# A change to a kernel

A Trainium2 kernel in raw Bass. Each change is traced through the code before it is run; then its result is given, and at the end why.

## The inputs

From the reference program:

~~~python
D_MODEL = 1024
BATCH = 1
SEQ = 512
DEPTH = 1
GRID_W = 64
CTX_LEN = 256
DA_HEADS = 4
DA_HEAD_DIM = 64
DA_V_DIM = 2 * DA_HEAD_DIM
DA_WIDTH = DA_HEADS * DA_V_DIM
HG_HEADS = 4
HG_HEAD_DIM = 128
HG_WIDTH = HG_HEADS * HG_HEAD_DIM
MIX_WIDTH = DA_WIDTH + HG_WIDTH
IN_WIDTH = 3 * DA_WIDTH + 5 * HG_WIDTH
SPLITS = (DA_WIDTH, 2 * DA_WIDTH, 3 * DA_WIDTH, 3 * DA_WIDTH + HG_WIDTH,
          3 * DA_WIDTH + 2 * HG_WIDTH, 3 * DA_WIDTH + 3 * HG_WIDTH, 3 * DA_WIDTH + 4 * HG_WIDTH)
CTX_KV_END = 3 * DA_WIDTH + 3 * HG_WIDTH
CTX_SPLITS = (DA_WIDTH, 2 * DA_WIDTH, 2 * DA_WIDTH + HG_WIDTH, 2 * DA_WIDTH + 2 * HG_WIDTH)
CHUNK = 64
Q_BLOCK = 128
N_EXPERTS = 16
CAPACITY_FACTOR = 2
EXPERT_FF = 1024
ROPE_THETA = 10000.0
NORM_EPS = 1e-6
N_MIXERS = 3
N_LAYERS_A = len(range(0, DEPTH, N_MIXERS))
N_LAYERS_B = len(range(1, DEPTH, N_MIXERS))
N_LAYERS_C = len(range(2, DEPTH, N_MIXERS))
RMS_EPS = 1e-6
D_FF = 4 * D_MODEL
CONV_W = 4
GDN_DK = 128
GDN_DV = 128
def setup_inputs(seed=0):
    out = dict(first_inputs(seed))
    for name, value in second_inputs(seed + 1).items():
        if name != "x":
            out[name + "_2"] = value
    return out
def setup_inputs(seed=0):
    import zlib
    import numpy as np
    out = dict(_drawn_inputs(seed))
    spreads = {}
    factors = {'norm_post_ffn': 3.047,
     'norm_mix_g_2': 3.326,
     'norm_mlp_g_2': 11.962,
     'gdn_o_norm_g_2': 18.12,
     'final_norm_g_2': 7.689}
    for name, (base, spread) in spreads.items():
        noise = np.random.default_rng([zlib.crc32(name.encode()), seed]).standard_normal(out[name].shape)
        drawn = base * np.exp(spread * noise) if base else spread * noise
        out[name] = jnp.asarray(drawn.astype(out[name].dtype))
    for name, factor in factors.items():
        out[name] = (out[name] * factor).astype(out[name].dtype)
    return out
~~~

## The kernel

This version passes the check below. Parts that the changes do not touch are left out, as marked.

~~~python
import math
import numpy as np
import concourse.bass as bass
import concourse.mybir as mybir
F32 = mybir.dt.float32
F32R = mybir.dt.float32r
# ... lines 7 to 12 stand in the diff
KD = D // P
T = 512
TC = 256
TT = T // P
CT = TC // P
TA = T + TC
AT = TA // P
COLS = 512
# ... lines 21 to 32 left out
KB = 1024
# ... lines 34 to 40 left out
def shape_constants():
    i = np.arange(P)
    ident = np.eye(P, dtype=np.float32)
# ... lines 44 to 49 left out
    upto = (i[:, None] <= i[None, :]).astype(np.float32)
    after = (i[:, None] > i[None, :]).astype(np.float32)
# ... lines 52 to 59 left out
    table = np.concatenate([ident, rot, upto, after, np.cos(ang), np.sin(ang), slot, slot_col], axis=1)
# ... lines 61 to 76 left out
def allocate(nc):
# ... lines 78 to 83 left out
    m.ident = m.table[:, 0:P]
    m.rot = m.table[:, P:2 * P]
    m.upto = m.table[:, 2 * P:3 * P]
    m.after = m.table[:, 3 * P:4 * P]
# ... lines 88 to 115 left out
    def arena(name, shape, kb, dtype=F32):
        size = int(np.prod(shape[1:])) * (1 if dtype == U8 else 4)
        assert kb * KB + size <= 122 * KB + 0, name
        return place(name, shape, work + int(kb * KB), dtype)
# ... lines 120 to 123 left out
    m.arena, m.scratch, m.small = arena, scratch, small
    m.bank = nc.alloc_psum_tensor("bank", [P, 8, COLS], F32)
    return m
def slab_source(I, s):
    def cut(w, n, r=0):
# ... lines 129 to 131 left out
    if s < S_REST:
        return cut(I["w_in"][0], IN_ORDER[s - S_IN])
    if s < S_OUT:
        return I["w_ada"][0, P * (s - S_REST):P * (s - S_REST + 1), 2 * D:6 * D]
    if s < S_EXP:
        return cut(I["w_out"][0], s - S_OUT)
# ... lines 138 to 141 left out
    if s < S_GOUT:
        return cut(I["gdn_w_in_2"][0], s - S_GIN)
    if s < S_MLP:
        return cut(I["gdn_w_out_2"][0], s - S_GOUT)
    r, n = divmod(s - S_MLP, 4)
    return cut(I["mlp_w1_2"][0], 2 * r + n) if n < 2 else cut(I["mlp_w2_2"][0], n - 2, r)
# ... lines 148 to 161 left out
def stream(eng, m, I, first, last, freed=None):
# ... lines 163 to 178 left out
        mm = pe.matmul(out, x, y, start=(start and i == 0), stop=(stop and i == 2))
    return mm
def chain(eng, sem):
    count = [0]
    def link(ins):
        count[0] += 1
        ins.then_inc(sem, 1)
        eng.wait_ge(sem, count[0])
    return link
def modulation(nc, m, I):
# ... lines 189 to 198 left out
    bank = m.bank
# ... lines 200 to 217 left out
    with nc.Block() as block:
# ... lines 219 to 242 left out
        def _(pe):
            def turn(k):
# ... lines 245 to 248 left out
                for t in range(AT):
# ... lines 250 to 252 left out
                    mm = pe.transpose(o, xn[:, t, k * P:(k + 1) * P], m.ident)
# ... lines 254 to 256 left out
            pe.transpose(bank[:, 0, 0:V_ROWS], rows[:, :], m.ident[0:V_ROWS, 0:V_ROWS])
            pe.transpose(bank[:, 0, V_CONV:V_ALL], conv_rows[:, :], m.ident[0:CONV_W * 24, 0:CONV_W * 24]).then_inc(vecs_turned, 1)
# ... lines 259 to 271 left out
            for j in range(4):
                mm = pe.transpose(bank[:, 2, j * P:(j + 1) * P], staged[:, j * P:(j + 1) * P], m.ident)
# ... lines 274 to 290 left out
        def _(dve):
            link = chain(dve, dve_step)
# ... lines 293 to 301 left out
            link(dve.reciprocal(rstd[:, :], sd[:, :]))
# ... lines 303 to 311 left out
            bias = m.vecs[:, V_BADA:V_BADA + 16].rearrange("p (g j) -> p g j", j=4).unsqueeze(3).to_broadcast([P, 4, 4, 2])
            link(dve.tensor_tensor(m.mod[:, 0:16, :].rearrange("p (g j) s -> p g j s", j=4), cols, bias, ALU.add))
            g = m.vecs[:, V_PREMIX:V_PREMIX + KD].unsqueeze(2).to_broadcast([P, KD, 2])
            dve.scalar_tensor_tensor(out=m.a1[:, :, :], in0=m.mod[:, 8:16, :], scalar=1.0, in1=g,
                                     op0=ALU.add, op1=ALU.mult)
def project_in(nc, m, I):
    bank = m.bank
# ... lines 319 to 321 left out
    NB = len(bufs)
# ... lines 323 to 347 left out
    lat, ctx = slice(TC, TA), slice(0, TC)
# ... lines 349 to 388 left out
    with nc.Block() as block:
# ... lines 390 to 396 left out
        def _(pe):
# ... lines 398 to 403 left out
            for q, (s, i, by_rows, made) in enumerate(quarters):
                pe.wait_ge(w_lo, q + 1)
                hi, lo = [shaped(b, by_rows) for b in bufs[q % NB]]
                for u in made:
# ... lines 408 to 412 left out
                    if by_rows:
# ... lines 414 to 416 left out
                        for k in range(2):
                            tok = slice(t0, t0 + P)
# ... lines 419 to 439 left out
        def _(act):
            def leading(q):
# ... lines 442 to 448 left out
                if q >= NB:
                    act.wait_ge(*used(q - NB))
                if q == 12:
                    act.wait_ge(masks_cast, 1)
                act.activation(shaped(bufs[q % NB][0], by_rows), slab_part(m, s, i, by_rows), ACT.Copy).then_inc(w_hi, 1)
# ... lines 454 to 462 left out
            for q in range(NQ):
# ... lines 464 to 469 left out
                if q + NB < NQ:
                    leading(q + NB)
# ... lines 472 to 483 left out
        def _(dve):
            def rest(q):
                s, i, by_rows, _ = quarters[q]
                dve.wait_ge(w_hi, q + 1)
                hi, lo = [shaped(b, by_rows) for b in bufs[q % NB]]
                dve.tensor_tensor(lo, slab_part(m, s, i, by_rows), hi, ALU.subtract).then_inc(w_lo, 1)
# ... lines 490 to 497 left out
            def sum_lambdas():
# ... lines 499 to 503 left out
                dve.tensor_tensor(diff[:, :], m.vecs[:, V_LB:V_LB + 8], m.vecs[:, V_LB + 8:V_LB + 16], ALU.subtract).then_inc(diff_ready, 1)
            def bounds():
                dve.wait_ge(lam_exp, 1)
                dve.tensor_tensor(m.neg_lam[:, :], le[:, 3:4], le[:, 2:3], ALU.subtract).then_inc(lam_step, 1)
# ... lines 508 to 517 left out
            for k in range(KD):
# ... lines 519 to 521 left out
                dve.tensor_tensor(h[1][:, k, lat], m.hT[:, k, lat], h[0][:, k, lat], ALU.subtract).then_inc(h_lo, 1)
                dve.wait_ge(c_hi, k + 1)
                dve.tensor_tensor(h[1][:, k, ctx], m.hT[:, k, ctx], h[0][:, k, ctx], ALU.subtract).then_inc(c_lo, 1)
                if k in (1, 3):
                    rest(k // 2)
            for q in range(NQ):
# ... lines 528 to 531 left out
                if q + NB < NQ:
                    rest(q + NB)
# ... lines 534 to 549 left out
    bank, q, k, v, out = m.bank, m.proj["qT"], m.proj["kT"], m.proj["v"], m.mix_da
# ... lines 551 to 673 left out
def recurrence(nc, m, I):
    bank, q, hv = m.bank, m.proj["hqT"], m.proj["hv"]
    z = (m.proj["zf"], m.proj["zb"])
    kl, qr, S = m.kl, m.qr, m.states
    nL = len(LEVELS)
    H = HEADS
    B = P // 2
# ... lines 681 to 707 left out
    def cut(h):
        return slice(h * P, (h + 1) * P)
    def pair(l):
        b = 2 * (l % 3)
        return bank[:, b:b + 2, :].rearrange("p a n -> p (a n)").rearrange("p (u n) -> p u n", n=B)
# ... lines 713 to 720 left out
    with nc.Block() as block:
# ... lines 722 to 738 left out
        def _(dve):
# ... lines 740 to 746 left out
            def grow_query(d, l, L):
# ... lines 748 to 751 left out
                dve.tensor_tensor(rows, rows, far.to_broadcast([P, H, far.shape[2], L]), ALU.mult).then_inc(q_side[d], 1)
            def grow_key(d, l, L):
# ... lines 754 to 758 left out
                dve.tensor_tensor(rows, rows, far.to_broadcast([P, far.shape[1], L]), ALU.mult).then_inc(k_side[d], 1)
            def read(l):
# ... lines 761 to 763 left out
                mask = m.near_masks[:, l, :].unsqueeze(1).to_broadcast([P, H * TT, B])
                dve.copy_predicated(near[:, :, :], mask, pair(l)).then_inc(read_out, 1)
# ... lines 766 to 785 left out
            for n, (d, j) in enumerate(gains):
# ... lines 787 to 794 left out
                for h in range(H):
                    at = h * AT + orders[d][j]
                    ins = dve.scalar_tensor_tensor(out=S[d][:, j, cut(h)], in0=S[d][:, j - 1, cut(h)], scalar=total(d, nL)[:, at:at + 1],
                                                   in1=bank[:, b, cut(h)], op0=ALU.mult, op1=ALU.add)
                ins.then_inc(state[d], 1)
# ... lines 800 to 864 left out
        def _(act):
# ... lines 866 to 873 left out
            for d in range(2):
                qh, kh = sides[d]
                act.wait_ge(product[d], nL)
                act.activation(m.scores[kh * B:(kh + 1) * B, :, :].rearrange("p h (c n) -> p (h c) n", n=P)[:, :, qh * B:(qh + 1) * B],
                               pair(cross)[kh * B:(kh + 1) * B], ACT.Copy).then_inc(cross_out, 1)
# ... lines 879 to 889 left out
    bank = m.bank
# ... lines 891 to 958 left out
def split_steps(m, tag, turned, parts):
    bank = m.bank
# ... lines 961 to 970 left out
    def dve_lo(dve, t):
        for i in range(2):
            dve.wait_ge(n.hi_out, 2 * t + i + 1)
            dve.tensor_tensor(place(parts[1], t, i), source(t, i), place(parts[0], t, i), ALU.subtract).then_inc(n.lo_out, 1)
# ... lines 975 to 979 left out
        mm = product3(pe, m.bank[:, u, cols], (w[0][:, k, :], w[1][:, k, :]), (h[0][:, k, cols], h[1][:, k, cols]),
                      k == 0, k == KD - 1)
    return mm
def mix_and_project(nc, m, I):
    bank, hv, hg, da = m.bank, m.proj["hv"], m.proj["hg"], m.mix_da
    sq = m.arena("mix_square", [P, 2, COLS], 24)
# ... lines 986 to 1025 left out
    with nc.Block() as block:
# ... lines 1027 to 1051 left out
        def _(pe):
# ... lines 1053 to 1092 left out
            for c in range(TT):
                lat = slice(c * P, (c + 1) * P)
                for h in range(HEADS):
                    cut = slice(h * P, (h + 1) * P)
# ... lines 1097 to 1134 left out
        def _(act):
# ... lines 1136 to 1147 left out
            def take(t):
# ... lines 1149 to 1151 left out
                for k in range(4):
                    ins = act.activation(m.h2T[:, k, t * P:(t + 1) * P], bank[:, 2 * t, k * P:(k + 1) * P], ACT.Identity,
                                         scale=m.a2[:, k:k + 1], bias=m.mod[:, 16 + k, 0:1])
                ins.then_inc(h_act, 1)
# ... lines 1156 to 1160 left out
            for c in range(TT + 1):
                if c < TT:
# ... lines 1163 to 1165 left out
                    act.activation(sq[:, c % 2, :], bank[:, c, :], ACT.Square).then_inc(squared, 1)
# ... lines 1167 to 1191 left out
        def _(dve):
            def rest(half, g):
                dve.wait_ge(w_hi_out, 2 * half + g + 1)
                dve.scalar_tensor_tensor(out=weight_lo(half)[:, 4 * g:4 * g + 4, :], in0=weight(half, g), scalar=m.mix_w[:, 4 * g:4 * g + 1],
                                         in1=w_hi[:, half, 4 * g:4 * g + 4, :], op0=ALU.mult, op1=ALU.subtract).then_inc(w_lo_out, 1)
            def mix_rest(t):
                for i in range(2):
                    dve.wait_ge(mix_hi, 2 * t + i + 1)
                    dve.tensor_tensor(a_lo[:, t % 2, 4 * i:4 * i + 4, :], turned_half(t, i), m.mixT[:, 4 * i:4 * i + 4, t * P:(t + 1) * P],
                                      ALU.subtract).then_inc(mix_lo, 1)
            def take(t):
                dve.wait_ge(n.turned, 2 * t + 2)
                for k in range(4, KD):
                    ins = dve.tensor_scalar(m.h2T[:, k, t * P:(t + 1) * P], bank[:, 2 * t + 1, (k - 4) * P:(k - 3) * P],
                                            m.a2[:, k:k + 1], m.mod[:, 16 + k, 0:1], ALU.mult, ALU.add)
                ins.then_inc(h_dve, 1)
            dve.tensor_copy(sel, m.ident.rearrange("p (g n) -> p g n", g=4)[:, :, 0:1].to_broadcast([P, 4, P])).then_inc(sel_ready, 1)
            dve.wait_ge(weights_in, 32)
            dve.tensor_scalar(m.mix_w[:, 0:HEADS], w[:, 0:1].to_broadcast([P, HEADS]), 1.0 - LAMBDA_INIT, None, ALU.mult).then_inc(mix_w_ready, 1)
            dve.tensor_copy(m.mix_w[:, HEADS:2 * HEADS], w[:, 1:2].to_broadcast([P, HEADS])).then_inc(mix_w_ready, 1)
# ... lines 1212 to 1215 left out
            dve.tensor_tensor(both, both, rstd[:, TT, :].unsqueeze(2).to_broadcast([P, TT * HEADS, P]), ALU.mult).then_inc(da_scaled, 1)
            for c in range(TT + 1):
                if c < TT:
                    dve.wait_ge(squared, c + 1)
                    dve.tensor_reduce(ss[:, c, :], heads(sq[:, c % 2, :]), AX.X, ALU.add).then_inc(summed, 1)
# ... lines 1221 to 1234 left out
            dve.tensor_reduce(fold[:, :], m.ident.rearrange("p (g n) -> p n g", g=4)[:, 0:EXPERTS, :], AX.X, ALU.add).then_inc(fold_ready, 1)
# ... lines 1236 to 1258 left out
def route(nc, m, I):
    bank = m.bank
# ... lines 1261 to 1278 left out
    with nc.Block() as block:
# ... lines 1280 to 1300 left out
        def _(dve):
            link = chain(dve, step)
# ... lines 1303 to 1305 left out
            dve.tensor_tensor(lg[:, :, :], raw, st[:, 0, :].unsqueeze(2).to_broadcast([P, TT, E]), ALU.subtract).then_inc(logit_less, 1)
# ... lines 1307 to 1309 left out
            dve.tensor_tensor(aff[:, :, :], ex[:, :, :], st[:, 2, :].unsqueeze(2).to_broadcast([P, TT, E]), ALU.mult).then_inc(aff_ready, 1)
            dve.wait_ge(aff_turned, 1)
            link(dve.tensor_copy(left[:, :], bank[0:E, 1, :]))
            for _ in range(CAP // 8):
                link(dve.max(top[:, :], left[:, :]))
                link(dve.match_replace(left[:, :], top[:, :], left[:, :], -1.0))
            link(dve.tensor_scalar(chosen[:, :], left[:, :], 0.0, None, ALU.is_lt))
            link(dve.tensor_tensor_scan(place[:, :], ones[:, :], chosen[:, :], 0.0, ALU.mult, ALU.add))
# ... lines 1318 to 1320 left out
def output_norms(m, done):
    bank, x, xn = m.bank, m.x, m.xn3
# ... lines 1323 to 1337 left out
    early = slice(0, T // 2)
    roots_in = m.sem("root_table_in")
    def sums(pe, t):
        for half in range(2):
            pe.matmul(bank[:, 2 * t + half, :], m.ident, m.moe[:, t, half * COLS:(half + 1) * COLS], start=True, stop=False)
    def leading(act, q):
        act.activation(shaped(m.gdn_ahead[q][0], False), slab_part(m, S_GIN, q, False), ACT.Copy).then_inc(w_hi, 1)
    def rest(dve, q):
        hi, lo = [shaped(b, False) for b in m.gdn_ahead[q]]
        dve.wait_ge(w_hi, q + 1)
        dve.tensor_tensor(lo, slab_part(m, S_GIN, q, False), hi, ALU.subtract).then_inc(w_lo, 1)
# ... lines 1349 to 1358 left out
    def tensor(pe):
        for t in range(TT):
            if t >= TT // 2:
                pe.wait_ge(done[1], 2 * EXPERTS)
                sums(pe, t)
            for half in range(2):
                cols = slice(half * COLS, (half + 1) * COLS)
                for part in range(2):
                    pe.wait_ge(done[part], 2 * EXPERTS)
# ... lines 1368 to 1424 left out
def experts(nc, m, I):
    bank = m.bank
    H = CAP
# ... lines 1428 to 1459 left out
    with nc.Block() as block:
# ... lines 1461 to 1468 left out
        def _(pe):
            def gather(i):
# ... lines 1471 to 1478 left out
                for t in range(TT):
                    pe.transpose(bank[:, 2, t * P:(t + 1) * P], m.onehot[:, t, :], m.ident)
# ... lines 1481 to 1494 left out
            def turn_hidden(e):
                pe.wait_ge(hid_ready, e + 1)
                for c in range(4):
                    mm = pe.transpose(bank[:, 6, c * P:(c + 1) * P], hid[:, c * P:(c + 1) * P], m.ident)
# ... lines 1499 to 1550 left out
        def _(act):
            def take_in(i):
                act.wait_ge(gathered, i + 1)
                for k in range(4):
                    ins = act.activation(xin[:, k, :], bank[:, 0, k * P:(k + 1) * P], ACT.Identity,
                                         scale=m.a2[:, k:k + 1], bias=m.mod[:, 16 + k, 0:1])
                ins.then_inc(xin_a, 1)
# ... lines 1558 to 1589 left out
        def _(dve):
            def mark(i):
                if i:
                    dve.wait_ge(onehot_used, i)
                dve.tensor_tensor(m.onehot[:, :, :].rearrange("p t (e c) -> p t e c", c=H),
                                  m.slot.unsqueeze(1).unsqueeze(1).to_broadcast([P, TT, 2, H]),
                                  m.posT[:, :, 2 * i:2 * i + 2].unsqueeze(3).to_broadcast([P, TT, 2, H]),
                                  ALU.is_equal).then_inc(onehot_ready, 1)
            def take_in(i):
                dve.wait_ge(gathered, i + 1)
                for k in range(4, KD):
                    ins = dve.tensor_scalar(xin[:, k, :], bank[:, 1, (k - 4) * P:(k - 3) * P], m.a2[:, k:k + 1],
                                            m.mod[:, 16 + k, 0:1], ALU.mult, ALU.add)
                ins.then_inc(xin_v, 1)
# ... lines 1604 to 1617 left out
            for e in range(EXPERTS + 1):
# ... lines 1619 to 1635 left out
                if e:
                    i, r = divmod(e - 1, 2)
                    for half in range(2):
                        dst = slice(r * H, (r + 1) * H), slice(half * COLS, (half + 1) * COLS)
                        dve.wait_ge(y_hi, 2 * (e - 1) + half + 1)
                        dve.tensor_tensor(m.y[1][dst], bank[half * H:(half + 1) * H, 7, :], m.y[0][dst], ALU.subtract).then_inc(y_lo, 1)
            tail.vector(dve)
def gdn_project(nc, m, I):
    bank = m.bank
# ... lines 1645 to 1647 left out
    NB = len(bufs)
    late = slice(T // 2, T)
# ... lines 1650 to 1668 left out
    with nc.Block() as block:
# ... lines 1670 to 1679 left out
        def _(pe):
# ... lines 1681 to 1691 left out
            for q in range(AHEAD, QKV):
                hi, lo = [shaped(b, False) for b in bufs[q % NB]]
# ... lines 1694 to 1698 left out
                for k in range(KD):
                    mm = product3(pe, bank[:, q % 8, :], (hi[:, k, :], lo[:, k, :]), both(k, slice(0, T)), k == 0, k == KD - 1)
# ... lines 1701 to 1708 left out
            for q in range(QKV, NQ):
                n, i = divmod(q - QKV, 4)
                hi, lo = [shaped(b, True) for b in bufs[q % NB]]
                pe.wait_ge(w_lo, q + 1 - AHEAD)
                for t in range(TT):
                    if i == 0:
                        pe.wait_ge(conv, 4 * (QKV - 8 + 4 * n + t + 1))
                    for k in range(2):
                        mm = product3(pe, bank[:, 4 * n + t, :], both(2 * i + k, slice(t * P, (t + 1) * P)),
# ... lines 1718 to 1723 left out
        def _(dve):
            def rest(q):
                by_rows = q >= QKV
                dve.wait_ge(w_hi, q + 1 - AHEAD)
                hi, lo = [shaped(b, by_rows) for b in bufs[q % NB]]
                dve.tensor_tensor(lo, slab_part(m, S_GIN + q // 4, q % 4, by_rows), hi, ALU.subtract).then_inc(w_lo, 1)
            dve.tensor_reduce(fold[:, :], m.ident.rearrange("p (g n) -> p n g", g=4)[:, 0:2 * GH, :], AX.X, ALU.add).then_inc(fold_ready, 1)
            rest(AHEAD)
            rest(AHEAD + 1)
            for u in range(QKV):
                x, a = bank[:, u % 8, :], acc[:, u % 2, :]
                if u == AHEAD + 2:
                    dve.wait_ge(rates_out, 1)
                    dve.wait_ge(rb_in, 32)
                    dve.tensor_tensor(tm[:, 0], m.rates[:, :, 0:GH], rb[:, 1, :].unsqueeze(1).to_broadcast([P, TT, GH]), ALU.add).then_inc(softplus, 1)
# ... lines 1739 to 1742 left out
                if u == AHEAD + 5:
# ... lines 1744 to 1749 left out
                    dve.tensor_tensor(m.g[:, :, :], tm[:, 0], rb[:, 0, :].unsqueeze(1).to_broadcast([P, TT, GH]), ALU.mult)
# ... lines 1751 to 1756 left out
                for d in range(1, CONV_W):
# ... lines 1758 to 1760 left out
                    if d == 1 and u + NB >= AHEAD + NB:
                        rest(u + NB)
            for q in range(QKV + NB, NQ):
                rest(q)
        @block.scalar
        def _(act):
            def leading(q):
                slab_wait(act, m, S_GIN + q // 4)
                if q >= AHEAD + NB:
                    act.wait_ge(used, q - NB + 1)
                act.activation(shaped(bufs[q % NB][0], q >= QKV), slab_part(m, S_GIN + q // 4, q % 4, q >= QKV),
# ... lines 1772 to 1775 left out
            for u in range(QKV):
                if u + NB >= AHEAD + NB:
                    leading(u + NB)
# ... lines 1779 to 1797 left out
            for q in range(QKV + NB, NQ):
# ... lines 1799 to 1812 left out
def gdn_pairs(nc, m, I):
    bank = m.bank
    B = P // 2
    NP = TT * 2
    gm = m.arena("g_after", [P, 2, COLS], 112)
    sq = m.arena("gdn_square", [P, 2, COLS], 116)
# ... lines 1819 to 1825 left out
    ee = m.scratch("pair_decay", [P, 2, COLS], 24)
# ... lines 1827 to 1841 left out
    turned = m.sem("gdn_turned")
    squared, k_out, v_out, summed, rooted = [m.sem(f"gdn_{n}") for n in ("squared", "k_out", "v_out", "sums", "rooted")]
    g_sums, g_exp = m.sem("g_sums"), m.sem("g_exp")
    gm_ready = m.sem("g_after_ready")
    d_ready = m.sem("pair_sums")
    dots_ready = m.sem("pair_dots")
# ... lines 1848 to 1857 stand in the diff
        hh, c = divmod(p, TT)
        return hh, c, 2 * c + hh, slice(4 * hh, 4 * hh + 4)
    def tokens(t, h):
        return t[:, :, h * P:(h + 1) * P]
    def unit_bank(n):
        return bank[:, 6 + n % 2, :].rearrange("p (t x) -> p t x", t=TT)
    with nc.Block() as block:
        @block.gpsimd
        def _(pool):
            def after_of(p):
                hh, c, b, hs = pair(p)
                if p >= 2:
# ... lines 1870 to 1890 stand in the diff
                kind, h = flat[n]
                if n >= 2:
                    prior = flat[n - 2][0]
                    if prior in (K, Q):
                        pe.wait_ge(squared, count((K, Q), n - 1))
                    if prior == K:
# ... lines 1897 to 1901 left out
                if kind == G:
                    for t in range(TT):
                        for i, tri in enumerate((m.upto, m.after, m.ones[:, :])):
# ... lines 1905 to 1908 left out
                for t in range(TT):
                    mm = pe.transpose(unit_bank(n)[:, t, :], m.qkvT[:, first_row[kind] + h, t * P:(t + 1) * P], m.ident)
                mm.then_inc(turned, 1)
            for n in range(place(1)):
                turn(n)
            for p in range(NP):
                hh, c, b, hs = pair(p)
                o = 2 * (p % 2)
# ... lines 1917 to 1927 stand in the diff
                    pe.matmul(bank[:, 4, h * P:(h + 1) * P], k, k, start=True, stop=True)
                    mm = pe.matmul(bank[:, 5, h * P:(h + 1) * P], k, q, start=True, stop=True)
                mm.then_inc(dots_ready, 1)
                pe.wait_ge(e_ready, p + 1)
                for h in range(4):
                    mm = pe.transpose(bank[:, o + 1, h * P:(h + 1) * P], ee[:, p % 2, h * P:(h + 1) * P], m.ident)
# ... lines 1934 to 1937 left out
        def _(act):
            def take(n):
# ... lines 1940 to 1951 left out
                act.activation(sq[:, u % 2, :], bank[:, 6 + n % 2, :], ACT.Square).then_inc(squared, 1)
# ... lines 1953 to 1956 left out
            for p in range(NP):
                o = 2 * (p % 2)
                act.wait_ge(d_ready, p + 1)
                if p >= 2:
                    act.wait_ge(done, p - 1)
                act.activation(ee[:, p % 2, :], bank[:, o, :], ACT.Exp).then_inc(e_ready, 1)
                for n in ahead(p):
# ... lines 1964 to 1970 stand in the diff
                if p == 2:
                    act.wait_ge(summed, GH)
                    act.activation(length[:, :, :], ss[:, 0], ACT.Sqrt, bias=m.eps[:, :]).then_inc(rooted, 1)
        @block.vector
        def _(dve):
            link = chain(dve, step)
            def take(n):
# ... lines 1978 to 1980 left out
                if kind == V:
                    dve.wait_ge(turned, count((K, Q, V), n + 1))
                    dve.tensor_tensor(tokens(m.vtok, h), unit_bank(n),
                                      beta_len[:, :, h:h + 1].to_broadcast([P, TT, P]), ALU.mult).then_inc(v_out, 1)
# ... lines 1985 to 1987 left out
                dve.tensor_reduce(ss[:, 0 if kind == K else 1, :, h:h + 1], sq[:, u % 2, :].rearrange("p (t x) -> p t x", t=TT),
                                  AX.X, ALU.add).then_inc(summed, 1)
            def neg_beta(hh):
                hs = slice(4 * hh, 4 * hh + 4)
                dve.wait_ge(summed, 4 * hh + 4)
                link(dve.tensor_scalar(per_sq[:, :, hs], ss[:, 0, :, hs], EPS, None, ALU.add))
# ... lines 1994 to 1999 stand in the diff
            for n in range(place(1)):
                take(n)
            neg_beta(0)
            for p in range(NP):
                hh, c, b, hs = pair(p)
                o = 2 * (p % 2)
                if p == 4:
                    dve.wait_ge(rooted, 1)
                    link(dve.reciprocal(inverse[:, :, :], length[:, :, :]))
                    link(dve.tensor_tensor(beta_len[:, :, :], m.beta[:, :, :], inverse[:, :, :], ALU.mult))
                for n in ahead(p):
                    take(n)
# ... lines 2012 to 2023 stand in the diff
                for n in behind(p):
                    take(n)
            dve.wait_ge(summed, 2 * GH)
            dve.tensor_scalar(m.q_eps[:, :, :], ss[:, 1], EPS, P * P * EPS, ALU.add, ALU.mult)
            dve.wait_ge(g_exp, 1)
            dve.wait_ge(beta_ready, 2)
            dve.tensor_tensor(m.neg_beta_decay[:, :, :], m.neg_beta[:, :, :], m.decays[:, 0], ALU.mult)
def gdn_inverse(nc, m, I):
    bank = m.bank
    B = P // 2
# ... lines 2034 to 2038 left out
    masks = m.arena("inv_masks", [P, len(LEVELS), B], 120.5, U8)
    ident, upper = m.inv_ident, m.inv_upper
    lower = m.scratch("inv_lower", [P, TT, G, 2, B], 24)
    negA = m.negA.rearrange("p (c s) h n -> p c (s h) n", c=TT)
    invT = m.invT.rearrange("p (c s) h n -> p c (s h) n", c=TT)
    last = len(LEVELS) - 1
# ... lines 2045 to 2051 stand in the diff
    lower_ready, lower_out = m.sem("inv_lower_ready"), m.sem("inv_lower_out")
    def half(d):
        return slice(d * B, (d + 1) * B)
    def x_bank(r, d):
        return bank[:, 2 * (r % 2) + d, 0:G * B].rearrange("p (g n) -> p g n", g=G)
    def delta_base(r):
        return 2 if r < TT and r % 2 else 4
    def delta_bank(r, s):
        return bank[:, delta_base(r) + s, 0:G * B].rearrange("p (g n) -> p g n", g=G)
    with nc.Block() as block:
        @block.sync
        def _(sp):
            sp.dma_start(w[:, :], I["gdn_o_norm_g_2"].partition_broadcast(P)).then_inc(w_in, 16)
        @block.gpsimd
        def _(pool):
# ... lines 2067 to 2074 stand in the diff
            for t in range(TT):
                pool.wait_ge(sig, t + 1)
                pool.tensor_tensor(m.gate[:, t, :], m.gate[:, t, :], sg[:, :], ALU.mult).then_inc(gated, 1)
                pool.wait_ge(gated, t + 1)
                heads = m.gate[:, t, :].rearrange("p (h n) -> p h n", n=P)
                pool.tensor_tensor(heads, heads, w[:, :].unsqueeze(1).to_broadcast([P, GH, P]), ALU.mult)
        @block.tensor
        def _(pe):
            def level0(c):
                if c >= 2:
                    pe.wait_ge(merged, c - 1)
                for h in range(GH):
                    for d in range(2):
                        mm = pe.matmul(delta_bank(c, h % 2)[half(d), h // 2, :], negA[half(d), c, h, half(d)], ident[half(d), :],
                                       start=True, stop=True)
                mm.then_inc(delta, 1)
            def first(r):
# ... lines 2092 to 2095 left out
                for g in range(G):
                    for d in range(2) if l < last else (1,):
                        for s in range(2):
                            cols = half(d) if l < last else half(0)
                            mm = pe.matmul(x_bank(r, d)[half(s), g, :], negA[half(d), c, 2 * g + s, cols], upper[half(d), c, g, s, :],
# ... lines 2101 to 2113 left out
            def turn(r):
# ... lines 2115 to 2118 left out
                for g in range(G):
                    mm = pe.transpose(bank[:, 6 + r % 2, g * P:(g + 1) * P], upper[:, c, g].rearrange("p s n -> p (s n)"), m.ident)
# ... lines 2121 to 2172 left out
        def _(dve):
            dve.wait_ge(masks_set, 2)
            for r, (l, c) in enumerate(rounds):
                dve.wait_ge(delta, r + 1)
                if l < last:
                    if r >= TT:
                        dve.wait_ge(lower_ready, r - TT + 1)
                    dve.copy_predicated(upper[:, c].rearrange("p g s n -> p s g n"),
                                        masks[:, l].unsqueeze(1).unsqueeze(1).to_broadcast([P, 2, G, B]),
# ... lines 2182 to 2185 left out
def gdn_scan(nc, m, I):
    bank = m.bank
    NB = TT * 2
    S = m.arena("gdn_state", [P, 2, COLS], 112)
# ... lines 2190 to 2196 left out
    def cut(h):
        return slice(h * P, (h + 1) * P)
    with nc.Block() as block:
        @block.tensor
        def _(pe):
            for c in range(TT):
                tok = slice(c * P, (c + 1) * P)
                for g in range(2 if c else 0):
                    pe.wait_ge(s_ready, 2 * (c - 1) + g + 1)
                    for h in range(4):
                        mm = pe.matmul(bank[:, g, cut(h)], m.qkvT[:, GH + 4 * g + h, tok], S[:, g, cut(h)], start=True, stop=True)
                    mm.then_inc(ks_ready, 1)
                for g in range(2 if c else 0):
                    if c >= 2:
                        pe.wait_ge(oi_ready, 2 * (c - 2) + g + 1)
                    for h in range(4):
                        mm = pe.matmul(bank[:, 2 + g, cut(h)], m.qkvT[:, 4 * g + h, tok], S[:, g, cut(h)], start=True, stop=True)
                    mm.then_inc(qs_ready, 1)
                for g in range(2):
# ... lines 2216 to 2218 left out
                    for h in range(4):
                        mm = pe.matmul(bank[:, 4 + g, cut(h)], m.invT[:, n, h, :], m.vtok[:, c, cut(4 * g + h)], start=True, stop=True)
                    mm.then_inc(new_ready, 1)
                for g in range(2):
                    n = 2 * c + g
                    pe.wait_ge(late_ready, n + 1)
                    for h in range(4):
                        mm = pe.matmul(bank[:, g, cut(h)], m.ktok[:, c, cut(4 * g + h)], late[:, g, cut(h)], start=True, stop=True)
                    mm.then_inc(ds_ready, 1)
                for g in range(2):
# ... lines 2229 to 2232 left out
                    for h in range(4):
                        mm = pe.matmul(bank[:, 6 + g, cut(h)], m.qkT[:, n, h, :], new[:, g, cut(h)], start=True, stop=True)
                    mm.then_inc(o_ready, 1)
        @block.scalar
        def _(act):
            act.activation(unused[:, :], m.eps[:, :], ACT.Sqrt)
            for c in range(TT):
# ... lines 2240 to 2250 left out
                for g in range(2 if c else 0):
# ... lines 2252 to 2254 left out
                    for h in range(4):
                        ins = act.activation(oi[:, g, cut(h)], bank[:, 2 + g, cut(h)], ACT.Copy,
                                             scale=m.decays[:, 0, c, 4 * g + h:4 * g + h + 1])
                    ins.then_inc(oi_ready, 1)
# ... lines 2259 to 2261 left out
        def _(dve):
            for c in range(TT):
                for g in range(2 if c else 0):
                    dve.wait_ge(ks_ready, 2 * (c - 1) + g + 1)
                    for h in range(4):
                        v = m.vtok[:, c, cut(4 * g + h)]
                        ins = dve.scalar_tensor_tensor(out=v, in0=bank[:, g, cut(h)],
                                                       scalar=m.neg_beta_decay[:, c, 4 * g + h:4 * g + h + 1], in1=v,
                                                       op0=ALU.mult, op1=ALU.add)
                    ins.then_inc(r_ready, 1)
                if c:
                    gate.dve_sum(dve, c - 1)
                for g in range(2):
                    n = 2 * c + g
                    dve.wait_ge(new_ready, n + 1)
                    dve.tensor_tensor(late[:, g, :].rearrange("p (h n) -> p h n", h=4),
                                      bank[:, 4 + g, :].rearrange("p (h n) -> p h n", h=4),
                                      m.decays[:, 1, c, 4 * g:4 * g + 4].unsqueeze(2).to_broadcast([P, 4, P]),
                                      ALU.mult).then_inc(late_ready, 1)
                for g in range(2):
# ... lines 2282 to 2285 left out
                    elif c < TT - 1:
                        dve.wait_ge(qs_ready, n - 1)
                        dve.wait_ge(s_ready, n - 1)
                        for h in range(4):
                            ins = dve.scalar_tensor_tensor(out=S[:, g, cut(h)], in0=S[:, g, cut(h)],
                                                           scalar=m.decays[:, 2, c, 4 * g + h:4 * g + h + 1],
                                                           in1=bank[:, g, cut(h)], op0=ALU.mult, op1=ALU.add)
                        ins.then_inc(s_ready, 1)
# ... lines 2294 to 2307 left out
def gate_steps(m):
    o, gate = m.vtok, m.gate
    sq = m.small("gdn_o_square", [P, D], 4 * KB)
# ... lines 2311 to 2314 left out
    n.squared, n.added, n.summed, n.rooted, n.inverse, n.scaled, n.done = [
        m.sem(f"gdn_gate_{s}") for s in ("squared", "added", "summed", "rooted", "inverse", "scaled", "done")]
    def heads(v):
        return v.rearrange("p (h n) -> p h n", n=P)
    def act_square(act, t):
        if t:
            act.wait_ge(n.added, t)
        act.activation(sq[:, :], o[:, t, :], ACT.Square).then_inc(n.squared, 1)
    def dve_sum(dve, t):
        dve.wait_ge(n.squared, t + 1)
        dve.tensor_reduce(ss[:, t, :], heads(sq[:, :]), AX.X, ALU.add).then_inc(n.added, 1)
# ... lines 2326 to 2333 left out
    def act_scale(act, t):
        act.wait_ge(n.inverse, t + 1)
        for h in range(GH):
            cut = slice(h * P, (h + 1) * P)
            ins = act.activation(o[:, t, cut], o[:, t, cut], ACT.Copy, scale=rstd[:, t, h:h + 1])
        ins.then_inc(n.scaled, 1)
    def dve_gate(dve, t):
        dve.wait_ge(n.scaled, t + 1)
        dve.tensor_tensor(o[:, t, :], o[:, t, :], gate[:, t, :], ALU.mult).then_inc(n.done, 1)
# ... lines 2343 to 2345 left out
def gdn_project_out(nc, m, I):
    bank = m.bank
# ... lines 2348 to 2356 left out
    early = slice(0, T // 2)
    gate = m.gate_steps
    o_turned, o_act, o_dve = m.sem("og_turned"), m.sem("og_by_act"), m.sem("og_by_dve")
    with nc.Block() as block:
# ... lines 2361 to 2368 left out
        def _(pe):
# ... lines 2370 to 2373 left out
            def turn_gated(t):
                pe.wait_ge(gate.done, t + 1)
                for k in range(KD):
                    mm = pe.transpose(bank[:, 2 * t + k // 4, (k % 4) * P:(k % 4 + 1) * P], m.vtok[:, t, k * P:(k + 1) * P], m.ident)
# ... lines 2378 to 2422 left out
        def _(dve):
# ... lines 2424 to 2435 left out
            for t in range(TT):
                if t:
                    h.dve_lo(dve, t - 1)
                if t == 1:
                    take(3)
                    for q in range(AHEAD):
                        hi, lo = [shaped(b, False) for b in m.mlp_bufs[q]]
                        dve.wait_ge(w_hi, q + 1)
                        dve.tensor_tensor(lo, slab_part(m, S_MLP, q, False), hi, ALU.subtract).then_inc(w_lo, 1)
# ... lines 2445 to 2447 left out
def mlp(nc, m, I, out):
    bank, x = m.bank, m.x
# ... lines 2450 to 2453 left out
    NB = len(bufs)
    r = m.arena("mlp_relu", [P, 2, T], 112)
    sq = m.arena("mlp_relu2", [P, 2, T], 116)
# ... lines 2457 to 2467 left out
    done, stored = m.sem("final_done"), m.sem("y_stored")
    y = out[0].rearrange("(t p) d -> p t d", p=P)
    def ups(q):
        return sum(n is None for _, _, _, n in quarters[:q])
    with nc.Block() as block:
        @block.sync
        def _(sp):
# ... lines 2475 to 2477 left out
            for t in range(TT):
                sp.wait_ge(done, t + 1)
# ... lines 2480 to 2482 left out
        def _(pe):
            for u in range(AHEAD):
                ahead_product(pe, m, u, [shaped(b, False) for b in bufs[u]], h_parts, slice(T // 2, T)).then_inc(used, 1)
            for q, (s, i, g, n) in list(enumerate(quarters))[AHEAD:]:
                pe.wait_ge(w_lo, q + 1 - AHEAD)
                hi, lo = [shaped(b, n is not None) for b in bufs[q % NB]]
# ... lines 2489 to 2495 left out
                else:
                    pe.wait_ge(up_lo, 8 * g + 2 * i + 2)
                    for t in range(TT):
                        if i == 0 and 2 * g + n:
                            pe.wait_ge(added, (2 * g + n - 1) * TT + t + 1)
                        for k in range(2):
                            tok = slice(t * P, (t + 1) * P)
# ... lines 2503 to 2506 left out
        def _(act):
            def leading(q):
                s, i, _, n = quarters[q]
                slab_wait(act, m, s)
                act.wait_ge(used, q - NB + 1)
                act.activation(shaped(bufs[q % NB][0], n is not None), slab_part(m, s, i, n is not None), ACT.Copy).then_inc(w_hi, 1)
            for q, (s, i, g, n) in enumerate(quarters):
# ... lines 2514 to 2519 left out
                if q + NB < NQ:
                    leading(q + NB)
                if n is None:
                    act.wait_ge(squared, u + 1)
                    act.activation(up[0][:, u % KD, :], sq[:, u % 2, :], ACT.Copy).then_inc(up_hi, 1)
# ... lines 2525 to 2534 left out
        def _(pool):
            for u in range(GROUPS * KD):
# ... lines 2537 to 2539 left out
                pool.tensor_tensor(sq[:, u % 2, :], r[:, u % 2, :], r[:, u % 2, :], ALU.mult).then_inc(squared, 1)
        @block.vector
        def _(dve):
            def rest(q):
                s, i, _, n = quarters[q]
                dve.wait_ge(w_hi, q + 1 - AHEAD)
                hi, lo = [shaped(b, n is not None) for b in bufs[q % NB]]
                dve.tensor_tensor(lo, slab_part(m, s, i, n is not None), hi, ALU.subtract).then_inc(w_lo, 1)
            for q, (s, i, g, n) in enumerate(quarters):
                if n is None:
                    u = ups(q)
                    dve.wait_ge(up_hi, u + 1)
                    dve.tensor_tensor(up[1][:, u % KD, :], sq[:, u % 2, :], up[0][:, u % KD, :], ALU.subtract).then_inc(up_lo, 1)
# ... lines 2553 to 2557 left out
                if q + NB < NQ:
                    rest(q + NB)
            dve.wait_ge(w_in, 16)
            for t in range(TT):
# ... lines 2562 to 2564 left out
                dve.scalar_tensor_tensor(out=x[:, t, :], in0=x[:, t, :], scalar=st[:, 2, t:t + 1], in1=w[:, :],
                                         op0=ALU.mult, op1=ALU.mult).then_inc(done, 1)
# ... lines 2567 to 2576 left out
        mm = pe.matmul(m.bank[q:q + 32, b + g // 4, :], m.silu_c[:, k, :], w[:, g * COLS:(g + 1) * COLS],
                       start=(k == first), stop=(k == last), skip_group_check=True)
# ... lines 2579 to 2586 left out
def build(nc, I, out, stop=None, dump=None):
# ... lines 2588 to 2618 left out
    NB = 2 * TT
# ... lines 2620 to 2624 left out
    m.qkT = m.arena("gdn_qkT", [P, NB, 4, P], 32)
    m.invT = m.arena("gdn_invT", [P, NB, 4, P], 80)
    m.negA = m.scratch("gdn_negA", [P, NB, 4, P], 0)
# ... lines 2628 to 2630 left out
    m.neg_beta = m.small("neg_beta", [P, TT, GH], 384)
# ... lines 2632 to 2638 left out
    def sem(name):
        held.append(nc.alloc_semaphore(name))
        return held[-1]
    m.sem = sem
# ... lines 2643 to 2668 left out
    I = {name: nc.dram_tensor(name, a.shape, mybir.dt.from_np(a.dtype), kind="ExternalInput").ap()
         for name, a in arrays.items()}
# ... lines 2671 to 2674 left out
~~~

## The check

Each version is built for the chip and then run in the instruction-level simulator with its race detector on. The run must end, and the outputs must be finite and agree with the reference within bounds. A version can fail by a data race, a semaphore race, a deadlock, NaN or inf, wrong values, a read of memory that it has not written, or a refusal by the build. The simulator fills memory that was never written with NaN and refuses most reads of bytes that still belong to an earlier tile.

## Change 1, to the kernel above

~~~diff
--- before.py
+++ after.py
@@ -7,6 +7,8 @@
 U8 = mybir.dt.uint8
 ALU = mybir.AluOpType
 ACT = mybir.ActivationFunctionType
+BF16 = mybir.dt.bfloat16
+FLOOR = -32768.0
 AX = mybir.AxisListType
 P = 128
 D = 1024
@@ -1848,10 +1850,11 @@
     dots_read = m.sem("pair_dots_read")
     e_ready, e_turned, eT_ready = m.sem("pair_exp"), m.sem("pair_exp_turned"), m.sem("pair_expT")
     beta_ready = m.sem("neg_beta_ready")
-    nb_ready = m.sem("pair_neg_beta")
+    unit = m.arena("unit_narrow", [P, P], 121.25, BF16)
+    beyond = m.arena("beyond_narrow", [P, P], 121.5, BF16)
+    floor_ready = m.sem("pair_floor_ready")
     step = m.sem("pair_step")
     done = m.sem("pair_done")
-    masked = m.sem("pair_masked")
     def heads(v):
         return v.rearrange("p (h n) -> p h n", h=4)
     def pair(p):
@@ -1870,21 +1873,10 @@
                     pool.wait_ge(d_ready, p - 1)
                 pool.tensor_tensor(heads(gm[:, p % 2, :]), m.after.unsqueeze(1).to_broadcast([P, 4, P]),
                                    m.g[:, c, hs].unsqueeze(2).to_broadcast([P, 4, P]), ALU.mult).then_inc(gm_ready, 1)
-            def mask(p):
-                b = pair(p)[2]
-                pool.wait_ge(dots_read, 2 * p + 2)
-                pool.tensor_tensor(m.qkT[:, b], m.qkT[:, b], m.upto.unsqueeze(1).to_broadcast([P, 4, P]), ALU.mult).then_inc(masked, 1)
             after_of(0)
             after_of(1)
-            for p in range(NP):
-                hh, c, b, hs = pair(p)
-                pool.wait_ge(beta_ready, hh + 1)
-                pool.tensor_tensor(m.negA[:, b], m.after.unsqueeze(1).to_broadcast([P, 4, P]),
-                                   m.neg_beta[:, c, hs].unsqueeze(2).to_broadcast([P, 4, P]), ALU.mult).then_inc(nb_ready, 1)
-                if p + 2 < NP:
-                    after_of(p + 2)
-                if p:
-                    mask(p - 1)
+            for p in range(NP - 2):
+                after_of(p + 2)
         @block.tensor
         def _(pe):
             def turn(n):
@@ -1917,11 +1909,17 @@
                 pe.wait_ge(gm_ready, p + 1)
                 if p >= 2:
                     pe.wait_ge(e_ready, p - 1)
-                pe.matmul(bank[:, o, :], m.upto, gm[:, p % 2, :], start=True, stop=True).then_inc(d_ready, 1)
+                pe.matmul(bank[:, o, :], m.upto, gm[:, p % 2, :], start=True, stop=False)
+                if p == 0:
+                    pe.wait_ge(floor_ready, 1)
+                for h in range(4):
+                    mm = pe.matmul(bank[:, o, h * P:(h + 1) * P], unit[:, :], beyond[:, :], start=False, stop=(h == 3))
+                mm.then_inc(d_ready, 1)
                 for n in ahead(p):
                     turn(n)
                 if p:
-                    pe.wait_ge(dots_read, 2 * p)
+                    pe.wait_ge(done, p)
+                    pe.wait_ge(dots_read, p)
                 for h in range(4):
                     q = m.qkvT[:, 4 * hh + h, c * P:(c + 1) * P]
                     k = m.qkvT[:, GH + 4 * hh + h, c * P:(c + 1) * P]
@@ -1964,7 +1962,7 @@
                     take(n)
                 act.wait_ge(e_turned, p + 1)
                 if p >= 2:
-                    act.wait_ge(dots_read, 2 * p - 2)
+                    act.wait_ge(dots_read, p - 1)
                 act.activation(eT[:, p % 2, :], bank[:, o + 1, :], ACT.Copy).then_inc(eT_ready, 1)
                 for n in behind(p):
                     take(n)
@@ -1994,6 +1992,10 @@
                 link(dve.reciprocal(per_sq[:, :, hs], per_sq[:, :, hs]))
                 dve.scalar_tensor_tensor(out=m.neg_beta[:, :, hs], in0=per_sq[:, :, hs], scalar=-1.0, in1=m.beta[:, :, hs],
                                          op0=ALU.mult, op1=ALU.mult).then_inc(beta_ready, 1)
+            dve.tensor_copy(unit[:, :], m.ident)
+            link(dve.tensor_tensor(beyond[:, :], m.upto, m.ident, ALU.subtract))
+            dve.tensor_scalar(beyond[:, :], beyond[:, :], FLOOR, None, ALU.mult).then_inc(floor_ready, 1)
+            dve.wait_ge(floor_ready, 1)
             link(dve.tensor_tensor(m.inv_ident[:, :], m.ident[:, 0:B], m.ident[:, B:P], ALU.add))
             dve.tensor_copy(m.inv_upper.rearrange("p c g s n -> p (c g s) n"),
                             m.inv_ident[:, :].unsqueeze(1).to_broadcast([P, TT * GH, B]))
@@ -2012,12 +2014,13 @@
                 if p == 1:
                     neg_beta(1)
                 dve.wait_ge(dots_ready, p + 1)
-                dve.wait_ge(nb_ready, p + 1)
-                neg = m.negA[:, b].rearrange("p h n -> p (h n)")
-                dve.tensor_tensor(neg, neg, bank[:, 4, :], ALU.mult).then_inc(dots_read, 1)
                 dve.wait_ge(e_ready, p + 1)
-                dve.wait_ge(dots_read, 2 * p + 1)
-                dve.tensor_tensor(neg, neg, ee[:, p % 2, :], ALU.mult).then_inc(done, 1)
+                dve.wait_ge(beta_ready, hh + 1)
+                for h in range(4):
+                    cut = slice(h * P, (h + 1) * P)
+                    ins = dve.scalar_tensor_tensor(out=m.negA[:, b, h, :], in0=bank[:, 4, cut], scalar=m.neg_beta[:, c, 4 * hh + h:4 * hh + h + 1],
+                                                   in1=ee[:, p % 2, cut], op0=ALU.mult, op1=ALU.mult)
+                ins.then_inc(done, 1)
                 dve.wait_ge(eT_ready, p + 1)
                 qk = m.qkT[:, b].rearrange("p h n -> p (h n)")
                 dve.tensor_tensor(qk, eT[:, p % 2, :], bank[:, 5, :], ALU.mult).then_inc(dots_read, 1)
@@ -2045,7 +2048,7 @@
     rounds = [(l, c) for l in range(last + 1) for c in range(TT)]
     N = len(rounds)
     NB = 2 * TT
-    masks_set, last_masked = m.sem("inv_masks_set"), m.sem("pair_last_masked")
+    masks_set = m.sem("inv_masks_set")
     zero_set = m.sem("inv_zero_set")
     x_ready, x_out = m.sem("inv_x_ready"), m.sem("inv_x_out")
     delta, merged = m.sem("inv_delta"), m.sem("inv_merged")
@@ -2067,8 +2070,6 @@
             for d in range(2):
                 pool.tensor_copy(masks[half(d), :, :], m.masks[half(d), 0:len(LEVELS), half(d)]).then_inc(masks_set, 1)
             pool.wait_ge(masks_set, 2)
-            pool.tensor_tensor(m.qkT[:, NB - 1], m.qkT[:, NB - 1], m.upto.unsqueeze(1).to_broadcast([P, 4, P]), ALU.mult).then_inc(last_masked, 1)
-            pool.wait_ge(last_masked, 1)
             pool.memset(invT[:, :, :, 0:B], 0.0).then_inc(zero_set, 1)
             pool.wait_ge(zero_set, 1)
             pool.wait_ge(w_in, 16)
~~~

### Trace

1. Hunks in order.
- Constants: `BF16`, `FLOOR = -32768.0`.
- Declarations: `nb_ready` and `masked` go. `unit` (arena, 121.25 KB), `beyond` (121.5 KB), both `[P, P]` BF16, and `floor_ready` arrive.
- Pool: `mask(p)` and the product that seeded `m.negA` go. Only `after_of(0..7)` remains.
- PE: the product into bank `o` gets `stop=False` and four added BF16 products over 128 columns each. `d_ready` moves to the last. The guard on banks 4 and 5 becomes `done >= p` and `dots_read >= p`.
- Act: the guard on `eT` goes from `dots_read >= 2p-2` to `p-1`.
- DVE setup: writes `unit` and `beyond`, increments `floor_ready`.
- DVE loop: two products on `negA` become four `scalar_tensor_tensor`, counted by `done` alone.
- Inverse: the last mask of `m.qkT` and `last_masked` go.

2. Space. `arena` counts 4 bytes per element, so 512 per tile. `unit`: 124160 + 512 = 124672. `beyond`: 124416 + 512 = 124928, and the limit is 122 * 1024 = 124928, so the assert holds with equality. In BF16 the real extents are 124160..124416 and 124416..124672, which are disjoint. `g_after` covers 112..116 KB and `gdn_square` 116..120 KB. The arenas of lines 1819 to 1825 are left out, so an overlap there cannot be tested.

3. Who writes `unit` and `beyond` before PE reads them? DVE issues `tensor_copy(unit)`, then `link(... beyond ... subtract)`, which waits for its own completion, then the in-place `tensor_scalar(...).then_inc(floor_ready, 1)`. The read-after-write on `beyond` is closed by the link. `unit` has no increment of its own. The Trainium skill's VectorE page says the next op starts only when the pipe empties unless it is not held, and warns that this is no visibility fence for a following read. Here, however, the link's wait stands between: the copy precedes the subtract on a strict FIFO queue, and the subtract's completion is awaited before the scaling starts. PE waits `floor_ready >= 1` at p=0, before the first read, and later trips follow on the same queue. Closed.

4. Can PE wait for ever at p=0? PE first runs `turn(n)` for n < `place(1)`, which may need DVE and Act to take units. DVE does the floor work before its `take(n)` loop, and that work reads only `m.ident` and `m.upto`. No cycle.

5. Values in bank `o`. The product gives d[m,n] = sum over k of upto[k,m] * after[k,n] * g[k], so k runs over n < k <= m. It is 0 for m <= n. `beyond` = (upto - ident) * FLOOR is -32768 for m < n and 0 elsewhere, and `unit` is the identity, so the added product places it unchanged. -32768 is a power of two and exact in BF16. `Exp` then gives 0 for m < n, 1 on the diagonal and the old decay below it. Finite zeros add nothing below the diagonal.

6. Accumulation flags. The first product has `start=True` over all 512 columns, so it clears the bank's bits and sets them on every column. Each later product has `start=False` on its own 128 columns and finds the bits set, so it adds. Is `stop` only on h=3 harmful? The PSUM page states that `last_mm` has no effect on hardware and that a synchronised partial read is allowed. Whether the check tracks groups by bank or by columns is not printed. Both operands of each added product are BF16 and the output is fp32 PSUM, which is legal. No other PE work falls inside the group.

7. `m.qkT`. It needs query >= key. `eT[j,i] = e[i,j]` is nonzero for i >= j, the diagonal included, which is exactly `upto`. Bank 5 is k by q in the same orientation. Thus both the pool mask and the last mask in the inverse are redundant.

8. `m.negA`. The old mask was `after`, which is strict. Now the diagonal holds neg_beta * k.k * 1, not zero. Does the inverse use it? Level 0 transposes whole 64-wide diagonal blocks of `negA`, then `copy_predicated` writes `upper` under `masks[:, l]`. `upper` starts as identity, and formerly the level 0 delta had a zero diagonal. A mask that included the diagonal would have erased those ones in the passing code, so it excludes the diagonal. At a later level, the current inverse T is block diagonal and the merged off-diagonal block is T11 A10 T00. A's diagonal reaches only the diagonal blocks, which must be masked out for the same reason. At the last level only `negA[half(1), ..., half(0)]` is read, with no diagonal in it. The suspicion closes.

9. The new DVE op: `in0` is bank 4 (the only PSUM input), the scalar is `[P, 1]` in SBUF, `in1` is `ee`, and output is fp32 SBUF. The result is dots * neg_beta * e, as before. For p=0..3, hh=0 needs `beta_ready >= 1`, set by `neg_beta(0)` before the loop. For p=4..7 it needs 2, set by `neg_beta(1)` at p=1. Both are earlier in DVE order, and the wait covers the pointer read. All of `negA[:, b]` is written, so the removed pool seed leaves no hole.

10. Banks 4 and 5. At p=1 PE waits `done >= 1` (bank 4 reads of p=0) and `dots_read >= 1` (bank 5 read). At p=7 it waits for 7 and 7. DVE reaches those from trip p-1, which needs from PE only signals given earlier, `dots_ready` and `e_turned` among them. No cycle and no overlap.

11. Buffers by parity. `ee` at p=2: `done >= 1` covers DVE's reads for p=0, while Act's own earlier `e_turned >= 1` covers PE's. `eT` at p=2: `dots_read >= 1` covers the product of p=0. At p=7 it waits for 6, the product of p=5, the same slot. Bank `o` waits `e_ready >= p-1`. Bank `o+1` is covered because `dots_read >= p` implies `eT_ready >= p`.

12. Pool: `after_of(p)` waits `d_ready >= p-1`, now after all five products of p-2, a stronger signal. `gm` is safe. In the inverse, the memset of `invT` (80 KB on) does not touch `qkT` (32..48 KB), so dropping `last_masked` exposes nothing. Each changed semaphore has one incrementing engine.

13. Weighing. The ordering, counts and arithmetic all close. The riskiest new access is the nonzero diagonal in `negA`, closed by the predicate on `upper` in the inverse. Residual risk lies in unprinted arenas near 121.25 KB and in how the check treats `stop` on part of a bank. The forecast is a pass.

Verdict before the run: it passes the check (chance of passing: 80 in 100).

### Result

The version passed the check. It also gave the right result on a Trainium2 chip.

## Why change 1 passed

A near version failed with a data race:

~~~text
RaceCondition: Single-core race (core 0)
WRITE(gdn_square_9031) without proper synchronization with prior op READ(gdn_square_9031) which is DVE instruction #772, but this WRITE is only synchronized with DVE instructions through #769.
Prior Instruction I-9483 : DVE TensorScalarPtr wait:S[pair_step]>=1 out=[dt.bfloat16@beyond_narrow_9042_set:[[128, 128], [1, 128]]] in=[dt.float32@gdn_square_9031_set:[[1024, 128], [1, 128]], -32768] op0=AluOpType.mult reverse0=False op1=AluOpType.bypass reverse1=False apply_transpose=False is_tensor_scalar_addr=False is_scalar_tensor_tensor=False is_tensor_tensor_scan=False negate_second_output=False  update:S[pair_floor_ready]++1
[cut]
~~~

From that version to this one:

~~~diff
--- before.py
+++ after.py
@@ -1994,6 +1994,6 @@
                                          op0=ALU.mult, op1=ALU.mult).then_inc(beta_ready, 1)
             dve.tensor_copy(unit[:, :], m.ident)
-            link(dve.tensor_tensor(sq[:, 0, 0:P], m.upto, m.ident, ALU.subtract))
-            dve.tensor_scalar(beyond[:, :], sq[:, 0, 0:P], FLOOR, None, ALU.mult).then_inc(floor_ready, 1)
+            link(dve.tensor_tensor(beyond[:, :], m.upto, m.ident, ALU.subtract))
+            dve.tensor_scalar(beyond[:, :], beyond[:, :], FLOOR, None, ALU.mult).then_inc(floor_ready, 1)
             dve.wait_ge(floor_ready, 1)
             link(dve.tensor_tensor(m.inv_ident[:, :], m.ident[:, 0:B], m.ident[:, B:P], ALU.add))
~~~

The easiest place to break was the scratch memory for the floor matrix. `beyond` is built in two DVE steps, and Act later writes `sq` with `ACT.Square`. In this version both steps work in `beyond` itself: `link(dve.tensor_tensor(beyond[:, :], m.upto, m.ident, ALU.subtract))`, then the in-place scaling. In this block Act never touches those bytes, and the only outside reader, PE, waits for `floor_ready`.

The near version kept the difference in `sq[:, 0, 0:P]`. Its message names the pair's first half: DVE instruction #772, I-9483, reads `gdn_square` and writes `beyond_narrow`, while a later WRITE is ordered only through DVE #769. The writer is not named; it is likely Act's first `act.activation(sq[:, u % 2, :], bank[:, 6 + n % 2, :], ACT.Square)`, because nothing printed makes Act wait for `floor_ready`. The wait on `floor_ready` stands on PE at p == 0, after `turn(n)` for the first units, and on DVE itself, so neither holds Act's first square back.

The rule comes from the message: a write must be synchronised with the earlier read of the same bytes by another instruction. The other new risks close too: the link orders the subtract before the scaling, `done >= p` and `dots_read >= p` free banks 4 and 5, and `eT` waits `dots_read >= p - 1`.

The trace in hindsight. The forecast was right. Step 3 decided it: the link and `floor_ready` order the writes to `unit` and `beyond` before PE reads them. It did not remark that the scratch is private to DVE until `floor_ready`, which is what the near version lacked. The recount holds: 124160 + 512 = 124672 and 124416 + 512 = 124928 = 122 * 1024; at p=7 PE waits for 7 and 7, and Act waits for 6. Step 8 inferred the diagonal's exclusion from the passing code, since the mask contents are left out. Steps 2 and 6 left open the unprinted arenas near 121.25 KB and the check's handling of `stop` on part of a bank; the pass in the simulator settles both for the check, and the right result on a chip is reported for this version.

To carry over. When a change builds a constant at the start of a block in borrowed scratch, check that the engine that next writes that scratch is ordered after the constant's last read; a semaphore that only the constant's consumer awaits does not by itself order that writer.
